# Intra-chunk score masks of the HGRN2 branch: the two directions summed on VectorE before a single output matmul

A Trainium2 kernel in raw Bass, reviewed for correctness before it was run.

## The reference

~~~python
import jax, jax.numpy as jnp
from jax import lax
import numpy as np
D_MODEL = 1024
BATCH = 1
SEQ = 256
DEPTH = 1
DEC_BATCH = 1
DEC_SEQ = 512
PAST_LEN = 128
N_META = 16
EPS = 1e-6
D_FF = 2816
SSD_D_INNER = D_MODEL
SSD_HEADDIM = 64
SSD_HEADS = SSD_D_INNER // SSD_HEADDIM
SSD_GROUPS = 4
SSD_STATE = 128
SSD_CONV = 5
SSD_CHUNK = 128
SSD_GN = SSD_GROUPS * SSD_STATE
SSD_CONV_DIM = SSD_D_INNER + 2 * SSD_GN
HG_WIDTH = D_MODEL
HG_HEADDIM = 128
HG_HEADS = HG_WIDTH // HG_HEADDIM
HG_CHUNK = 64
IN_WIDTHS = (SSD_D_INNER, SSD_CONV_DIM, 2 * SSD_HEADS, HG_WIDTH, 2 * HG_WIDTH, HG_WIDTH, HG_WIDTH, 2 * D_MODEL)
IN_COLS = sum(IN_WIDTHS)
kernel_name = 'hybrid_ssd_hgrn2_bidir_encoder'
def _split_points(widths):
    pts, acc = [], 0
    for w in widths[:-1]:
        acc += w
        pts.append(acc)
    return pts
def rmsnorm(x, w):
    xf = x.astype(jnp.float32)
    y = xf * lax.rsqrt(jnp.mean(xf * xf, axis=-1, keepdims=True) + EPS)
    return (y * w.astype(jnp.float32)).astype(x.dtype)
def swiglu(h, w_gate_up, w_down):
    g, u = jnp.split(h @ w_gate_up, 2, axis=-1)
    return (jax.nn.silu(g) * u) @ w_down
def _pad_front(u, n):
    return jnp.pad(u, [(0, 0), (n, 0)] + [(0, 0)] * (u.ndim - 2))
def _flip(u):
    return jnp.flip(u, axis=1)
def depthwise_conv_centred(u, w, bias):
    c = u.shape[-1]
    y = lax.conv_general_dilated(u, w.reshape(SSD_CONV, 1, c), window_strides=(1,),
                                 padding=[(SSD_CONV // 2, SSD_CONV // 2)],
                                 dimension_numbers=('NWC', 'WIO', 'NWC'), feature_group_count=c)
    return y + bias
def ssd_chunked(x, dt, A, Bm, Cm):
    b, T, H, P = x.shape
    G, N = Bm.shape[2], Bm.shape[3]
    Hg = H // G
    Q = SSD_CHUNK
    c = T // Q
    acs = jnp.cumsum((dt * A).reshape(b, c, Q, G, Hg), axis=2)
    xdt = (x * dt[..., None]).reshape(b, c, Q, G, Hg, P)
    Bc = Bm.reshape(b, c, Q, G, N)
    Cc = Cm.reshape(b, c, Q, G, N)
    mask = jnp.tril(jnp.ones((Q, Q), dtype=bool))[:, :, None, None]
    seg = acs[:, :, :, None] - acs[:, :, None, :]
    Lm = jnp.exp(jnp.where(mask, seg, -jnp.inf))
    CB = jnp.einsum('bctgn,bcsgn->bctsg', Cc, Bc)
    y_diag = jnp.einsum('bctsg,bctsgh,bcsghp->bctghp', CB, Lm, xdt)
    decay_to_end = jnp.exp(acs[:, :, -1:] - acs)
    states = jnp.einsum('bcsgn,bcsgh,bcsghp->bcghpn', Bc, decay_to_end, xdt)
    chunk_decay = jnp.exp(acs[:, :, -1])
    def step(h, inp):
        st, dec = inp
        return dec[..., None, None] * h + st, h
    h0 = jnp.zeros((b, G, Hg, P, N), x.dtype)
    _, prev = lax.scan(step, h0, (jnp.moveaxis(states, 1, 0), jnp.moveaxis(chunk_decay, 1, 0)))
    prev = jnp.moveaxis(prev, 0, 1)
    y_off = jnp.einsum('bctgn,bcghpn,bctgh->bctghp', Cc, prev, jnp.exp(acs))
    return (y_diag + y_off).reshape(b, T, H, P)
def hgrn2_chunked(q, k, v, logf):
    b, T, H, K = q.shape
    V = v.shape[-1]
    Q = HG_CHUNK
    c = T // Q
    q = q.reshape(b, c, Q, H, K)
    k = k.reshape(b, c, Q, H, K)
    v = v.reshape(b, c, Q, H, V)
    bcs = jnp.cumsum(logf.reshape(b, c, Q, H, K), axis=2)
    ref = bcs[:, :, Q // 2:Q // 2 + 1]
    qe = q * jnp.exp(bcs - ref)
    ke = k * jnp.exp(ref - bcs)
    mask = jnp.tril(jnp.ones((Q, Q), dtype=bool))
    A = jnp.where(mask, jnp.einsum('bcthk,bcshk->bchts', qe, ke), 0.0)
    o_intra = jnp.einsum('bchts,bcshv->bcthv', A, v)
    kv = jnp.einsum('bcshk,bcshv->bchkv', k * jnp.exp(bcs[:, :, -1:] - bcs), v)
    chunk_decay = jnp.exp(bcs[:, :, -1])
    def step(S, inp):
        upd, dec = inp
        return dec[..., None] * S + upd, S
    S0 = jnp.zeros((b, H, K, V), q.dtype)
    _, prev = lax.scan(step, S0, (jnp.moveaxis(kv, 1, 0), jnp.moveaxis(chunk_decay, 1, 0)))
    prev = jnp.moveaxis(prev, 0, 1)
    o_inter = jnp.einsum('bcthk,bchkv->bcthv', q * jnp.exp(bcs), prev)
    return (o_intra + o_inter).reshape(b, T, H, V)
def ssd_branch(z, xbc, dt_raw, conv_w, conv_b, dt_bias, a_log, d_skip, norm_w):
    f32 = jnp.float32
    b, L, _ = xbc.shape
    xbc = jax.nn.silu(depthwise_conv_centred(xbc.astype(f32), conv_w.astype(f32), conv_b.astype(f32)))
    xs = xbc[..., :SSD_D_INNER].reshape(b, L, SSD_HEADS, SSD_HEADDIM)
    Bm = xbc[..., SSD_D_INNER:SSD_D_INNER + SSD_GN].reshape(b, L, SSD_GROUPS, SSD_STATE)
    Cm = xbc[..., SSD_D_INNER + SSD_GN:].reshape(b, L, SSD_GROUPS, SSD_STATE)
    dt = jax.nn.softplus(dt_raw.astype(f32).reshape(b, L, 2, SSD_HEADS) + dt_bias.astype(f32))
    A = -jnp.exp(a_log.astype(f32))
    npad = SSD_CHUNK - N_META
    xp, Bp, Cp, dtp = (_pad_front(u, npad) for u in (xs, Bm, Cm, dt))
    y_fwd = ssd_chunked(xp, dtp[:, :, 0], A[0], Bp, Cp)
    y_bwd = _flip(ssd_chunked(_flip(xp), _flip(dtp[:, :, 1]), A[1], _flip(Bp), _flip(Cp)))
    y = (y_fwd + y_bwd)[:, npad:] + d_skip.astype(f32)[:, None] * xs
    y = y.reshape(b, L, SSD_D_INNER) * jax.nn.silu(z.astype(f32))
    return rmsnorm(y, norm_w)
def hgrn2_branch(hq, hf, hi, hg, lb, norm_w):
    f32 = jnp.float32
    b, L, _ = hq.shape
    q = jax.nn.silu(hq.astype(f32)).reshape(b, L, HG_HEADS, HG_HEADDIM)
    v = hi.astype(f32).reshape(b, L, HG_HEADS, HG_HEADDIM)
    lbf = lb.astype(f32).reshape(2, HG_HEADS, HG_HEADDIM)
    f = lbf + (1.0 - lbf) * jax.nn.sigmoid(hf.astype(f32).reshape(b, L, 2, HG_HEADS, HG_HEADDIM))
    k = 1.0 - f
    logf = jnp.log(f)
    npad = HG_CHUNK - N_META
    qp, vp, kp, lfp = (_pad_front(u, npad) for u in (q, v, k, logf))
    o_fwd = hgrn2_chunked(qp, kp[:, :, 0], vp, lfp[:, :, 0])
    o_bwd = _flip(hgrn2_chunked(_flip(qp), _flip(kp[:, :, 1]), _flip(vp), _flip(lfp[:, :, 1])))
    o = (o_fwd + o_bwd)[:, npad:]
    o = o * lax.rsqrt(jnp.mean(o * o, axis=-1, keepdims=True) + EPS) * norm_w.astype(f32).reshape(HG_HEADS, HG_HEADDIM)
    return o.reshape(b, L, HG_WIDTH) * jax.nn.silu(hg.astype(f32))
def hybrid_mixer(h, w_in, conv_w, conv_b, dt_bias, a_log, d_skip, ssd_norm, ssd_w_proj,
                 lb, hg_norm, hg_w_proj, w_out):
    proj = h @ w_in
    z, xbc, dt_raw, hq, hf, hi, hg, gates = jnp.split(proj, _split_points(IN_WIDTHS), axis=-1)
    branch_a = ssd_branch(z, xbc, dt_raw, conv_w, conv_b, dt_bias, a_log, d_skip, ssd_norm) @ ssd_w_proj
    branch_b = hgrn2_branch(hq, hf, hi, hg, lb, hg_norm) @ hg_w_proj
    ga, gb = jnp.split(jax.nn.sigmoid(gates.astype(jnp.float32)), 2, axis=-1)
    merged = ga * branch_a + gb * branch_b
    return (merged @ w_out).astype(h.dtype)
def encoder_trunk(x, meta_tokens, ffn1_norm, ffn1_w_gate_up, ffn1_w_down, mix_norm, w_in,
                  ssd_conv_w, ssd_conv_b, ssd_dt_bias, ssd_a_log, ssd_d, ssd_norm, ssd_w_proj,
                  hg_lb_table, hg_norm, hg_w_proj, w_out, ffn2_norm, ffn2_w_gate_up, ffn2_w_down,
                  final_norm):
    b = x.shape[0]
    meta = jnp.broadcast_to(meta_tokens[None].astype(x.dtype), (b, N_META, x.shape[-1]))
    h = jnp.concatenate([meta, x], axis=1)
    lb_all = jnp.cumsum(jax.nn.softmax(hg_lb_table.astype(jnp.float32), axis=1), axis=1)
    for l in range(DEPTH):
        h = h + 0.5 * swiglu(rmsnorm(h, ffn1_norm[l]), ffn1_w_gate_up[l], ffn1_w_down[l])
        h = h + hybrid_mixer(rmsnorm(h, mix_norm[l]), w_in[l], ssd_conv_w[l], ssd_conv_b[l],
                             ssd_dt_bias[l], ssd_a_log[l], ssd_d[l], ssd_norm[l], ssd_w_proj[l],
                             lb_all[:, l], hg_norm[l], hg_w_proj[l], w_out[l])
        h = h + 0.5 * swiglu(rmsnorm(h, ffn2_norm[l]), ffn2_w_gate_up[l], ffn2_w_down[l])
    return rmsnorm(h, final_norm)[:, N_META:]
def setup_inputs(seed: int = 0) -> dict:
    key = jax.random.key(seed)
    ks = jax.random.split(key, 26)
    nrm = lambda k, shape, scale: jax.random.normal(k, shape, jnp.float32) * scale
    gain = lambda k, shape: 1.0 + 0.05 * jax.random.normal(k, shape, jnp.float32)
    dt0 = jnp.exp(jax.random.uniform(ks[0], (DEPTH, 2, SSD_HEADS), jnp.float32, np.log(1e-3), np.log(1e-1)))
    return {
        'x_prompt': nrm(ks[1], (BATCH, SEQ, D_MODEL), 1.0),
        'x_sample': nrm(ks[2], (DEC_BATCH, DEC_SEQ, D_MODEL), 1.0),
        'meta_tokens': nrm(ks[3], (N_META, D_MODEL), 1.0),
        'ffn1_norm': gain(ks[4], (DEPTH, D_MODEL)),
        'ffn1_w_gate_up': nrm(ks[5], (DEPTH, D_MODEL, 2 * D_FF), D_MODEL ** -0.5),
        'ffn1_w_down': nrm(ks[6], (DEPTH, D_FF, D_MODEL), D_FF ** -0.5),
        'mix_norm': gain(ks[7], (DEPTH, D_MODEL)),
        'w_in': nrm(ks[8], (DEPTH, D_MODEL, IN_COLS), D_MODEL ** -0.5),
        'ssd_conv_w': nrm(ks[9], (DEPTH, SSD_CONV, SSD_CONV_DIM), SSD_CONV ** -0.5),
        'ssd_conv_b': nrm(ks[10], (DEPTH, SSD_CONV_DIM), 0.02),
        'ssd_dt_bias': dt0 + jnp.log(-jnp.expm1(-dt0)),
        'ssd_a_log': jnp.log(jax.random.uniform(ks[11], (DEPTH, 2, SSD_HEADS), jnp.float32, 1.0, 16.0)),
        'ssd_d': gain(ks[12], (DEPTH, SSD_HEADS)),
        'ssd_norm': gain(ks[13], (DEPTH, SSD_D_INNER)),
        'ssd_w_proj': nrm(ks[14], (DEPTH, SSD_D_INNER, D_MODEL), SSD_D_INNER ** -0.5),
        'hg_lb_table': nrm(ks[15], (2, DEPTH + 1, HG_WIDTH), 0.1),
        'hg_norm': gain(ks[16], (DEPTH, HG_WIDTH)),
        'hg_w_proj': nrm(ks[17], (DEPTH, HG_WIDTH, D_MODEL), HG_WIDTH ** -0.5),
        'w_out': nrm(ks[18], (DEPTH, D_MODEL, D_MODEL), D_MODEL ** -0.5),
        'ffn2_norm': gain(ks[19], (DEPTH, D_MODEL)),
        'ffn2_w_gate_up': nrm(ks[20], (DEPTH, D_MODEL, 2 * D_FF), D_MODEL ** -0.5),
        'ffn2_w_down': nrm(ks[21], (DEPTH, D_FF, D_MODEL), D_FF ** -0.5),
        'final_norm': gain(ks[22], (D_MODEL,)),
    }
def reference(x_prompt, x_sample, meta_tokens, ffn1_norm, ffn1_w_gate_up, ffn1_w_down, mix_norm, w_in,
              ssd_conv_w, ssd_conv_b, ssd_dt_bias, ssd_a_log, ssd_d, ssd_norm, ssd_w_proj,
              hg_lb_table, hg_norm, hg_w_proj, w_out, ffn2_norm, ffn2_w_gate_up, ffn2_w_down, final_norm):
    y_prompt = encoder_trunk(x_prompt, meta_tokens, ffn1_norm, ffn1_w_gate_up, ffn1_w_down, mix_norm, w_in,
                             ssd_conv_w, ssd_conv_b, ssd_dt_bias, ssd_a_log, ssd_d, ssd_norm, ssd_w_proj,
                             hg_lb_table, hg_norm, hg_w_proj, w_out, ffn2_norm, ffn2_w_gate_up, ffn2_w_down,
                             final_norm)
    y_sample = encoder_trunk(x_sample, meta_tokens, ffn1_norm, ffn1_w_gate_up, ffn1_w_down, mix_norm, w_in,
                             ssd_conv_w, ssd_conv_b, ssd_dt_bias, ssd_a_log, ssd_d, ssd_norm, ssd_w_proj,
                             hg_lb_table, hg_norm, hg_w_proj, w_out, ffn2_norm, ffn2_w_gate_up, ffn2_w_down,
                             final_norm)
    return (y_prompt, y_sample)
_drawn_inputs = setup_inputs
def setup_inputs(seed=0):
    import zlib
    import numpy as np
    out = dict(_drawn_inputs(seed))
    spreads = {}
    factors = {'ssd_conv_b': 3.891,
     'ssd_d': 5.606,
     'hg_lb_table': 8.0,
     'hg_norm': 4.17,
     'ffn2_norm': 3.323}
    for name, (base, spread) in spreads.items():
        noise = np.random.default_rng([zlib.crc32(name.encode()), seed]).standard_normal(out[name].shape)
        drawn = base * np.exp(spread * noise) if base else spread * noise
        out[name] = __import__('jax').numpy.asarray(drawn.astype(out[name].dtype))
    for name, factor in factors.items():
        out[name] = (out[name] * factor).astype(out[name].dtype)
    return out
~~~

## The kernel before

This version passed the check below.

Parts that the change does not touch are left out, as marked.

~~~python
from contextlib import ExitStack
import concourse.bass as bass
from concourse import mybir
P = 128
F32 = mybir.dt.float32
F32R = mybir.dt.float32r
I32 = mybir.dt.int32
ALU = mybir.AluOpType
ACT = mybir.ActivationFunctionType
D = 1024
KT = D // P
D_FF = 2816
N_META, N_P, N_S = 16, 256, 512
NT = N_META + N_P + N_S
NX = N_P + N_S
HEADS, GROUPS, HPG, STATE, PD = 16, 4, 4, 128, 64
TAPS = 5
HH = 8
EPS = 1e-6
BANK = 512
PC = 2 * BANK - NT
SPLIT = NT - BANK
# ... lines 23 to 25 left out
FF_GROUPS = [(0, 8), (8, 7), (15, 7)]
assert FF_GROUPS[-1][0] + FF_GROUPS[-1][1] == D_FF // P
CI = 2 + N_META + N_P + 2 + N_META + N_S + 2
CO = CI - (TAPS - 1)
CO_META = [0, N_META + N_P + 2]
NC = NX // P
CP = N_P // P
CO_CHUNK = [N_META + P * c + (0 if c < CP else 2 + N_META) for c in range(NC)]
META = NC
FFN_JOBS = sum(2 * n + KT for _, n in FF_GROUPS)
J_DT = FFN_JOBS
J_SSD = J_DT + 1
J_PA = J_SSD + 6 * GROUPS
J_HG = J_PA + 2 * KT
J_PB = J_HG + 5 * HH
J_WO = J_PB + 2 * KT
J_FF2 = J_WO + KT
JOBS = J_FF2 + FFN_JOBS
LOD0, LOD1 = J_SSD + 7, J_PA + 5
LODS = LOD1 - LOD0 + 1
# ... lines 46 to 63 left out
def build(nc, x_prompt, x_sample, meta_tokens, ffn1_norm, ffn1_w_gate_up, ffn1_w_down, mix_norm, w_in,
# ... lines 65 to 67 left out
    with ctx:
        def sb(name, shape, dt=F32, where=ctx):
            return where.enter_context(nc.sbuf_tensor(name, shape, dt))
        def sem(name):
            return ctx.enter_context(nc.semaphore(name))
# ... lines 73 to 82 left out
        incl = [sb(f"incl{d}", [P, P]) for d in range(2)]
        incl64 = [sb(f"incl64{d}", [P, P]) for d in range(2)]
        eps = sb("eps", [P, 1])
        lb = sb("lb", [P, 2, KT])
# ... lines 87 to 105 left out
        norm_w = {n: vec_b[:, KT * k:KT * (k + 1)] for k, n in enumerate(["ffn1", "mix", "ssd", "hg", "ffn2", "final"])}
        def scope(make):
            with ExitStack() as s:
                return make(lambda name, shape, dt=F32: sb(name, shape, dt, s))
        def ffn_mem(new, t):
            return dict(h=new(f"h{t}", [P, KT, NT]), t=new(f"gate{t}", [P, NT]), p=new(f"prod{t}", [P, NT]),
                        ah=new(f"ah{t}", [P, 8, NT], F32R), al=new(f"al{t}", [P, 8, NT], F32R),
                        io=[new(f"io{t}_{s}", [P, D]) for s in range(2)],
                        xs=new(f"xs{t}", [P, 2, D]), va=new(f"va{t}", [P, P]), vb=new(f"vb{t}", [6 * KT, P]))
        f1 = scope(lambda new: ffn_mem(new, 1))
        f2 = scope(lambda new: ffn_mem(new, 2))
        m_dt = scope(lambda new: [new(f"dtw{k}", [2 * HEADS, NT]) for k in range(7)])
        m_s = scope(lambda new: dict(
            ya=new("ya", [P, KT, NX]), _pad=new("pad_s", [P, KT * N_META]),
            ci=[new(f"ci{s}", [P, CI]) for s in range(2)], ca=new("ca", [P, CO]),
            co=[new(f"co{s}", [P, CO]) for s in range(4)], gw=new("gw", [P, TAPS + 1, 4]), gn=new("gn", [P, 2]),
            gd=new("gd", [P, HPG]), gdt=new("gdt", [P, NC, 2, HPG]), gw_t=new("gw_t", [P, NC + 1, 2, HPG]),
            gcd=new("gcd", [P, NC, 2, HPG]), gec=new("gec", [P, NC, 2, HPG]),
            gah=new("gah", [P, NC, 2, HPG]), gal=new("gal", [P, NC, 2, HPG]),
            xbt=new("xbt", [P, NC + 2, 3 * P]), xw=new("xw", [P, 4, 2 * P]),
            xdt=[[new(f"xdt{s}{d}", [P, 2 * P]) for d in range(2)] for s in range(2)],
            prev=[new(f"prev{d}", [P, NC, 2 * P]) for d in range(2)],
            rh=[new(f"rh{u}", [P, HPG, P], F32R) for u in range(3)],
            rl=[new(f"rl{u}", [P, HPG, P], F32R) for u in range(3)],
            e=[new(f"e{u}", [P, HPG, P]) for u in range(4)]))
        m_a = scope(lambda new: dict(lo=new("ya_lo", [P, KT, NX], F32R), _pad=new("pad_a", [P, KT * N_META]),
                                     ga=new("ga", [P, KT, NX]), hi=new("ya_hi", [P, KT, NX], F32R)))
        m_h = scope(lambda new: dict(
            yb=new("yb", [P, KT, NX]), _pad=new("pad_h", [P, KT * N_META]),
            s=[[new(f"s{a}{d}", [P, NT]) for d in range(2)] for a in range(2)],
            v=[new(f"v{a}", [P, NT]) for a in range(2)], k=new("k", [P, NT]), b=new("b", [P, NT]),
            q=[[new(f"q{c}{d}", [P, NT]) for c in range(4)] for d in range(2)],
            reset=new("reset", [P, NT + 1]), dec=[new(f"dec{d}", [P, 2 * NC]) for d in range(2)],
            lo=new("hlo", [P, 2, 2]), nw=new("hnw", [P, 1]), turn=new("turn", [P, NC]),
            vt=new("vt", [P, NC + 1, P]), kt=[new(f"kt{d}", [P, NC + 1, P]) for d in range(2)],
            prev=[new(f"hprev{d}", [P, 2 * NC, P]) for d in range(2)],
            am=[[new(f"am{s}{d}", [P, P]) for d in range(2)] for s in range(2)]))
        m_b = scope(lambda new: dict(lo=new("yb_lo", [P, KT, NX], F32R), _pad=new("pad_b", [P, KT * N_META]),
                                     hi=new("yb_hi", [P, KT, NX], F32R), mh=new("mh", [P, KT, NX], F32R),
                                     ml=new("ml", [P, KT, NX], F32R)))
        x_sq = f1["xs"].rearrange("p s (t k) -> p s t k", k=P)
        nb = tmp + sq
        xws = [m_s["xw"][:, n, :] for n in range(4)] + [m_s["co"][n // 3][:, 2 * P * (n % 3):2 * P * (n % 3 + 1)] for n in range(6)]
        cbm = m_s["prev"][1].rearrange("p c (d t) -> p d c t", d=2)
        yoff = m_s["prev"][0]
        zs, ys = [v[:, 0:NX] for v in sq], [v[:, 0:NX] for v in tmp]
        gate, prod = zs, ys
        back = [v[:, 0:NX] for v in (rs, acc)]
        hg, hq = zs, ys
        dif, osq = rs, acc[:, 0:NX]
        slot = [ctx.enter_context(nc.psum_tensor(f"slot{s}", [P, 2 * BANK], F32)) for s in range(2)]
        aux2 = [ctx.enter_context(nc.psum_tensor(f"aux{s}", [P, 2 * BANK], F32)) for s in range(2)]
        out_ps = slot + aux2
        aux = [aux2[b // 2][:, BANK * (b % 2):BANK * (b % 2 + 1)] for b in range(4)]
        h_spill = nc.dram_tensor("h_spill", (P, KT, NX), F32, kind="Internal").ap()
        m_spill = nc.dram_tensor("m_spill", (KT, P, NX), F32, kind="Internal").ap()
        vec_in = sem("vec_in")
        const_ok = sem("const_ok")
        vec_mm = sem("vec_mm")
        lb_sub, lb_exp, dec_ok = sem("lb_sub"), sem("lb_exp"), sem("dec_ok")
        vec_ok = sem("vec_ok")
        x_in = [sem(f"x_in{s}") for s in range(2)]
        x_mm = sem("x_mm")
        x_ok = sem("x_ok")
        raw_in = [sem(f"raw_in{s}") for s in range(2)]
        w_hi, w_lo, w_lod = sem("w_hi"), sem("w_lo"), sem("w_lod")
        dense_done = sem("dense_done")
        slot_free = [sem(f"slot_free{s}") for s in range(2)]
        a_hi_ok, a_ok = sem("a_hi_ok"), sem("a_ok")
        sq_ok, acc_ok = sem("sq_ok"), sem("acc_ok")
        norm_mm, rs_ln, rs_ok = sem("norm_mm"), sem("rs_ln"), sem("rs_ok")
        tmp_ok, xh_ok = sem("tmp_ok"), sem("xh_ok")
        xn_ok = [sem("xn_even"), sem("xn_odd")]
        spill_out, spill_in = sem("spill_out"), sem("spill_in")
        dve_step, act_step, pool_step = sem("dve_step"), sem("act_step"), sem("pool_step")
        dt_exp, dt_ok, dt_mm, dt_tok, dt_sum, dt_dec, dt_all = (
            sem(n) for n in ("dt_exp", "dt_ok", "dt_mm", "dt_tok", "dt_sum", "dt_dec", "dt_all"))
        z_ok, conv_ok, co_ok, tr_mm, tr_ok = (sem(n) for n in ("z_ok", "conv_ok", "co_ok", "tr_mm", "tr_ok"))
        gat_ok, xw_ok, up_mm, up_ok = sem("gat_ok"), sem("xw_ok"), sem("up_mm"), sem("up_ok")
        off_mm, off_ok, yoff_ok = sem("off_mm"), sem("off_ok"), sem("yoff_ok")
        rh_ok, rl_ok, seg_mm, exp_ok = sem("rh_ok"), sem("rl_ok"), sem("seg_mm"), sem("exp_ok")
        cb_mm, cbm_ok, wy_ok = sem("cb_mm"), sem("cbm_ok"), sem("wy_ok")
        xdt_ok, y_mm, yz_ok, ya_ok = sem("xdt_ok"), sem("y_mm"), sem("yz_ok"), sem("ya_ok")
        pa_hi, pa_lo = sem("pa_hi"), sem("pa_lo")
        pm_out, m_in = [sem("pm_out0"), sem("pm_out1")], [sem("m_in0"), sem("m_in1")]
        f_ok, ln_ok, bc_ok, d_ok, e_ok, k_ok, q_ok = (sem(n) for n in ("f_ok", "ln_ok", "bc_ok", "d_ok", "e_ok", "k_ok", "q_ok"))
        ht_mm, ht_ok, kv_mm, kv_ok, a_mm, am_ok, o_mm = (
            sem(n) for n in ("ht_mm", "ht_ok", "kv_mm", "kv_ok", "a_mm", "am_ok", "o_mm"))
        osq_ok, os_mm, ors_ln, ors_ok, yb_ok = (sem(n) for n in ("osq_ok", "os_mm", "ors_ln", "ors_ok", "yb_ok"))
        mg_ok, mh_ok, ml_ok = sem("mg_ok"), sem("mh_ok"), sem("ml_ok")
        out_mm, out_ok = sem("out_mm"), [sem("out_ok0"), sem("out_ok1")]
        out_done = [sem("out_done0"), sem("out_done1")]
        S_UPD = [(0, META), (0, META + 1), (1, 1), (1, 5), (0, 0), (1, 4), (0, 2), (1, 3), (0, 3), (0, 4)]
        UP_BANK = [2, 3, 0, 1, 2]
        S_UNITS = [(c, d) for c in range(NC) for d in range(2)]
        S_STEPS = [((0, 1, 2), ()), ((3, 4, 5), (0,)), ((6, 7, 8), (1, 2)), ((9, 10, 11), (3,)), ((), (4, 5))]
        Y_STEP = [1, 2, 2, 3, 4, 4]
        def wait(eng, sem_, n, v, G):
            if G[1] is not None or v + n * G[0] > 0:
                eng.wait_ge(sem_, lin(v + n * G[0], n, G[1]))
        H_BANKS = [[(0, -1)], [(1, 3), (1, 11)], [(0, 0), (0, 4), (1, 2), (1, 10)], [(0, 1), (0, 5), (1, 1), (1, 9)],
                   [(0, 2), (0, 6), (1, 8)], [(0, 7), (1, 7)], [(0, 8), (1, 6)], [(0, 9), (1, 5)], [(0, 10)]]
        H_UPD = [v for b in H_BANKS for v in b]
        H_END = [sum(map(len, H_BANKS[:u + 1])) for u in range(len(H_BANKS))]
        X_TILES = [(meta_tokens, 0, N_META, 0)] + [(x_prompt[0], P * c, P, N_META + P * c) for c in range(CP)] + \
            [(x_sample[0], P * c, P, N_META + N_P + P * c) for c in range(NC - CP)]
        FFNS = [(0, f1, 0, ffn1_w_gate_up[0], ffn1_w_down[0]), (J_FF2, f2, N_META, ffn2_w_gate_up[0], ffn2_w_down[0])]
        def ffn_groups(j0):
            out = []
            for n, (f, k) in enumerate(FF_GROUPS):
                out.append((n, f, k, j0, j0 + 2 * k))
                j0 += 2 * k + KT
            return out
        def low_ready(eng, s, n=0, i=None):
            if LOD0 <= s <= LOD1:
                eng.wait_ge(w_lod, lin(s - LOD0 + 1, n, i))
            else:
                eng.wait_ge(w_lo, lin(s + 1 - (LODS if s > LOD1 else 0), n, i))
        block = ctx.enter_context(nc.Block())
        @block.sync
        def _(sp):
            def load(src, k, s, n=0, i=None):
                if s >= 2:
                    low_ready(sp, s - 2, n, i)
# ... lines 230 to 259 left out
            W = w_in[0]
            load(W[:, DT0:DT0 + P], KT, J_DT)
            S_COLS = ((X0, 2 * P), (X0 + P, 2 * P), (B0, P), (C0, P), (Z0, 2 * P), (Z0 + P, 2 * P))
# ... lines 263 to 294 left out
        def _(pe):
            def job(k, hi, lo, c0, off, s, n=0, i=None, ready=None, late=False):
                b = s % 2
                low_ready(pe, s, n, i)
# ... lines 299 to 317 left out
            def norm_sum(n, c0):
                pe.wait_ge(acc_ok, 9 * (n + 1))
                for u, v in halves(c0):
                    mm = pe.matmul(aux2[0][:, PC + u:PC + v], ones[:, :], acc[:, u:v], start=True, stop=True)
                mm.then_inc(norm_mm, 1)
            def ffn(j0, m, c0, r, nf):
# ... lines 324 to 348 left out
            norm_sum(1, 0)
            job(KT, xh, xl, 0, 0, J_DT, ready=(xh_ok, xn_ok, KT + 1), late=True)
            dtf, daf = m_dt[5], m_dt[6]
            def dt_part():
# ... lines 353 to 360 left out
                for d in range(2):
                    pe.matmul(aux[1][:, 0:32 * NC].rearrange("p (c d h) -> p c d h", d=2, h=HEADS)[:, :, d, :],
                              strict[d][:, :].bitcast(F32), da_t[:, 0:NC, d, :], start=True, stop=True, skip_group_check=True)
                pe.matmul(aux[1][:, 192:384], ones[:, :], da_t[:, 0:NC, :, :], start=True, stop=True, skip_group_check=True)
                for d in range(2):
                    pe.matmul(aux[2][:, 0:32 * NC].rearrange("p (c d h) -> p c d h", d=2, h=HEADS)[:, :, d, :],
                              incl[d][:, :], da_t[:, 0:NC, d, :], start=True, stop=True, skip_group_check=True)
                pe.matmul(aux[1][0:N_META, 384:400], strict[0][0:N_META, 0:N_META].bitcast(F32), da_t[0:N_META, META, 0, :],
                          start=True, stop=True, skip_group_check=True).then_inc(dt_sum, 1)
            def ssd_turn(G):
                wait(pe, co_ok, 4, 3, G)
# ... lines 372 to 379 left out
            def ssd_states(G):
                wait(pe, yz_ok, 2 * NC, 0, G)
                wait(pe, tr_ok, NC + 2, NC + 2, G)
                for n, (d, c) in enumerate(S_UPD):
# ... lines 384 to 388 left out
                    mm = pe.matmul(aux[UP_BANK[n // 2]][:, h:h + 2 * P], m_s["xbt"][0:k, q, 2 * P:3 * P], xws[n][0:k, :],
                                   start=True, stop=True)
                    if n % 2:
                        mm.then_inc(up_mm, 1)
# ... lines 393 to 395 left out
                for c in range(NC):
                    t = CO_CHUNK[c]
                    mm = pe.matmul(aux[2 + c // 4][:, P * (c % 4):P * (c % 4 + 1)], m_s["co"][2][:, t:t + P], m_s["co"][3][:, t:t + P],
                                   start=True, stop=True)
                mm.then_inc(cb_mm, 1)
                for c in range(NC):
# ... lines 402 to 404 left out
                    for d in range(2):
                        if not (d == 1 and c in (CP - 1, NC - 1)):
                            mm = pe.matmul(aux[c % 2][:, 2 * P * d:2 * P * (d + 1)], m_s["co"][3][:, t:t + P], m_s["prev"][d][:, c, :],
                                           start=True, stop=True)
                    mm.then_inc(off_mm, 1)
            def ssd_step(k, G):
# ... lines 411 to 423 left out
                for c in outs:
# ... lines 425 to 428 left out
                    for q in range(2):
                        h = 2 * P * (c % 2) + P * q
                        pe.matmul(aux[3][:, h:h + P], yoff[:, c, P * q:P * (q + 1)], ident[:, :], start=True, stop=False,
                                  skip_group_check=True)
                        for hh in (2 * q, 2 * q + 1):
                            for d in range(2):
                                mm = pe.matmul(aux[3][PD * (hh % 2):PD * (hh % 2 + 1), h:h + P], m_s["xdt"][c % 2][d][:, PD * hh:PD * (hh + 1)],
                                               m_s["e"][(2 * c + d) % 4][:, hh, :], start=False, stop=(d == 1), skip_group_check=True)
                if outs:
                    mm.then_inc(y_mm, 1)
# ... lines 439 to 450 left out
            with pe.Fori(0, GROUPS - 1) as g:
                G, N = (0, g), (1, g)
# ... lines 453 to 477 left out
            def hg_turn(j, i=None):
# ... lines 479 to 481 left out
                pe.wait_ge(yb_ok, lin(j, 2, i))
                for n, (v, blocks) in enumerate(((m_h["v"][s], (0, 1, 2, 3)), (m_h["v"][s], (4, 5, META)),
                                                 (m_h["q"][0][3], (0, 1, 2, 3)), (m_h["q"][0][3], (4, 5, META)),
                                                 (m_h["q"][1][3], (0, 1, 2, 3)), (m_h["q"][1][3], (4, 5)))):
                    if n >= 4:
                        pe.wait_ge(ht_ok, lin(6 * j + n - 3, 12, i))
                    for q, c in enumerate(blocks):
                        k, t = (N_META, 0) if c == META else (P, N_META + P * c)
                        mm = pe.transpose(aux[n % 4][0:k, P * q:P * (q + 1)], v[:, t:t + k], ident[:, :])
                    mm.then_inc(ht_mm, 1)
            def hg_states(j, first, last, i=None):
                pe.wait_ge(ht_ok, lin(6 * j + 6, 12, i))
                for u in range(first, last):
                    if u >= 4:
                        pe.wait_ge(kv_ok, lin(len(H_UPD) * j + H_END[u - 4], 2 * len(H_UPD), i))
                    for q, (d, c) in enumerate(H_BANKS[u]):
                        r0, r1, p = (0, N_META, META) if c < 0 else (64 * (c % 2), 64 * (c % 2) + 64, c // 2)
                        mm = pe.matmul(aux[u % 4][:, P * q:P * (q + 1)], m_h["kt"][d][r0:r1, p, :], m_h["vt"][r0:r1, p, :],
                                       start=True, stop=True)
                    mm.then_inc(kv_mm, 1)
            def hg_outputs(j, i=None):
                def within(p):
                    if p < 2:
                        pe.wait_ge(kv_ok, lin(len(H_UPD) * j + H_END[(5, 8)[p]], 2 * len(H_UPD), i))
                    else:
                        pe.wait_ge(am_ok, lin(12 * j + 2 * (p - 1), 24, i))
                    t = N_META + P * p
                    for d in range(2):
                        mm = pe.matmul(aux[1 - p % 2][:, P * d:P * (d + 1)], m_h["q"][d][2][:, t:t + P], m_h["q"][d][1][:, t:t + P],
                                       start=True, stop=True)
                    mm.then_inc(a_mm, 1)
                pe.wait_ge(q_ok, lin(4 * (j + 1), 8, i))
                within(0)
                for p in range(NC):
                    if p + 1 < NC:
                        within(p + 1)
                    pe.wait_ge(am_ok, lin(12 * j + 2 * p + 2, 24, i))
                    out = aux2[1][:, 2 * P + P * p:2 * P + P * (p + 1)]
                    for d in range(2):
                        pe.matmul(out, m_h["vt"][:, p, :], m_h["am"][p % 2][d][:, :], start=(d == 0), stop=False,
                                  skip_group_check=True)
                    for u in range(2):
                        c, t = 2 * p + u, N_META + P * p + 64 * u
                        for d in range(2):
                            if d == 1 and c in (2 * CP - 1, 2 * NC - 1):
                                continue
                            mm = pe.matmul(out[:, 64 * u:64 * u + 64], m_h["prev"][d][:, c, :], m_h["q"][d][0][:, t:t + 64],
                                           start=False, stop=True, skip_group_check=True)
                    mm.then_inc(o_mm, 1)
            def hg_sums(j, i=None):
                pe.wait_ge(osq_ok, lin(j + 1, 2, i))
                for u, v in halves(N_META):
                    mm = pe.matmul(aux2[0][:, PC + u:PC + v], ones[:, :], osq[:, u - N_META:v - N_META], start=True, stop=True)
                mm.then_inc(os_mm, 1)
            def hg_step(j, i=None):
                hg_job(j + 1, 0, i)
                hg_turn(j, i)
                hg_job(j + 1, 1, i)
                hg_states(j, 0, 4, i)
                hg_job(j + 1, 2, i)
                hg_states(j, 4, len(H_BANKS), i)
                hg_outputs(j, i)
                hg_job(j + 1, 3, i)
                hg_sums(j, i)
                hg_job(j + 1, 4, i)
            for c in range(5):
                hg_job(0, c)
            with pe.Fori(0, HH // 2 - 1) as i:
                hg_step(0, i)
                hg_step(1, i)
            hg_step(HH - 2)
            job(KT, xh, xl, N_META, 0, J_PB)
            hg_turn(HH - 1)
            hg_states(HH - 1, 0, len(H_BANKS))
            hg_outputs(HH - 1)
            job(KT, xh, xl, N_META, 0, J_PB + 1)
            hg_sums(HH - 1)
# ... lines 559 to 582 left out
        def _(act):
# ... lines 584 to 605 left out
            def down(m, c0, s, r, last):
                def pair(s, i, end=False):
                    for c in range(2):
                        if not (end and c == 1):
# ... lines 610 to 615 left out
                if s + KT == JOBS:
                    with act.Fori(0, KT // 2 - 1) as i:
                        pair(s, i)
                    pair(s + KT - 2, None, True)
                else:
                    with act.Fori(0, KT // 2) as i:
# ... lines 622 to 704 left out
            with act.Fori(0, GROUPS - 1) as g:
                G, N = (0, g), (1, g)
# ... lines 707 to 751 left out
            def hg_exps(j, d, i=None):
                q, b = m_h["q"][d], m_h["b"]
                act.wait_ge(bc_ok, lin(2 * j + d + 1, 4, i))
                act.wait_ge(o_mm, lin(NC * j, 2 * NC, i))
                act.activation(q[0][:, N_META:], b[:, N_META:], ACT.Exp).then_inc(e_ok, 1)
                act.wait_ge(d_ok, lin(2 * (2 * j + d) + 1, 8, i))
# ... lines 758 to 772 left out
            def hg_turn(j, i=None):
                vt, kt = m_h["vt"], m_h["kt"]
                for n, (dst, c, m) in enumerate(((vt, 0, 0), (vt, 4, 1), (kt[0], 0, 0), (kt[0], 4, 1), (kt[1], 0, 0), (kt[1], 4, 0))):
                    act.wait_ge(ht_mm, lin(6 * j + n + 1, 12, i))
                    k = 4 if c == 0 else 2
                    ins = act.activation(dst[:, c:c + k, :], aux[n % 4][:, 0:P * k].rearrange("p (c k) -> p c k", k=P), ACT.Copy)
                    if m:
                        ins = act.activation(dst[0:N_META, META, :], aux[n % 4][0:N_META, 2 * P:3 * P], ACT.Copy)
                    ins.then_inc(ht_ok, 1)
            def hg_squares(j, i=None):
                act.wait_ge(o_mm, lin(NC * (j + 1), 2 * NC, i))
                act.wait_ge(yb_ok, lin(j, 2, i))
                act.activation(osq, aux2[1][:, PC + N_META:], ACT.Square).then_inc(osq_ok, 1)
            def hg_rms(j, i=None):
# ... lines 787 to 790 left out
                act.activation(osq, osq, ACT.Exp, scale=-0.5).then_inc(ors_ok, 1)
            def hg_step(j, i=None, scan=True):
                n, s = j + 1, J_HG + 5 * (j + 1)
                split(s + 1, 10, i)
# ... lines 795 to 816 left out
            act.wait_ge(pm_out[1], 16 * (KT // 2))
            hg_step(-1, scan=False)
            with act.Fori(0, HH // 2 - 1) as i:
                hg_step(0, i)
# ... lines 821 to 839 left out
            with act.Fori(1, KT // 2) as i:
# ... lines 841 to 847 left out
                merged(1, i)
            down(f2, N_META, J_WO, 3, True)
            rms(3, N_META)
            normed(2, N_META)
# ... lines 852 to 859 left out
        def _(dve):
# ... lines 861 to 986 left out
            U = len(S_UPD)
# ... lines 988 to 1094 left out
            with dve.Fori(0, GROUPS - 1) as g:
                G, N = (0, g), (1, g)
# ... lines 1097 to 1104 left out
                low(J_SSD + 6 + 5, 6, g)
                scan_vectors(N)
                gates(S_STEPS[4][1], G)
                weighted(G)
                ssd_states(N, J_SSD + 6 + 6)
                own.leave(GROUPS - 1)
            for k in range(5):
                decays(k, last)
                low(J_PA + 1 + k, 0, None)
                gates(S_STEPS[k][1], last)
                masked(k, last)
            weighted(last)
            def low_parts(m, src, base):
                for t in range(KT):
                    dve.wait_ge(pa_hi, base + t + 1)
                    dve.tensor_tensor(m["lo"][:, t, :], src[:, t, :], m["hi"][:, t, :].bitcast(F32), ALU.subtract).then_inc(pa_lo, 1)
            low_parts(m_a, m_s["ya"], 0)
            dve.wait_ge(rs_ok, 3)
            with dve.Fori(0, KT // 2) as i:
                own.enter(i, 2)
                for c in range(2):
                    j = J_PA + KT + c
                    ga = m_a["ga"][:, bass.ds(i * 2 + c, 1), :]
                    dve.wait_ge(slot_free[(J_PA + c) % 2], lin((J_PA + c) // 2 + 1, 1, i))
                    one(dve.tensor_tensor(ga, ga, rs[:, N_META:], ALU.mult))
                    dve.wait_ge(dense_done, lin(j + 1, 2, i))
                    dve.wait_ge(pm_out[c], lin(0, 16, i))
                    dve.tensor_tensor(prod[c], ga, slot[j % 2][:, PC + N_META:], ALU.mult).then_inc(slot_free[j % 2], 1)
                own.leave(KT // 2)
            q_, k_, b_, s_ = m_h["q"], m_h["k"], m_h["b"], m_h["s"]
            main = lambda v: v[:, N_META:N_META + NX].rearrange("p (c t) -> p c t", t=64)
            dve.wait_ge(dense_done, J_HG)
            for v in (m_h["reset"][:, :],):
                one(dve.memset(v, 1.0))
            own.add(dve.memset(m_h["reset"][:, 0:1], 0.0))
            one(dve.memset(m_h["reset"][:, N_META::64], 0.0))
            for v in m_h["am"]:
                for d in range(2):
                    own.add(dve.memset(v[d][:, :], 0.0))
            own.wait()
            def of(j, i):
                return slice(j, j + 1) if i is None else bass.ds(i * 2 + j, 1)
            def hg_gates(j, d, i=None):
                jj, f, c0 = J_HG + 5 * j + d, s_[j % 2][d], N_META * d
                if j or d:
                    dve.wait_ge(k_ok, lin(2 * (2 * j + d), 8, i))
                own.add(dve.tensor_copy(m_h["lo"][:, d, 0:1], oml[:, d, of(j, i)]))
                own.add(dve.tensor_copy(m_h["lo"][:, d, 1:2], lb[:, d, of(j, i)]))
                own.wait()
                dve.wait_ge(slot_free[jj % 2], lin(jj // 2 + 1, 5, i))
                one(dve.tensor_scalar(f[:, c0:], f[:, c0:], m_h["lo"][:, d, 0:1], m_h["lo"][:, d, 1:2], ALU.mult, ALU.add))
                dve.tensor_scalar(k_[:, c0:], f[:, c0:], -1.0, 1.0, ALU.mult, ALU.add).then_inc(f_ok, 1)
            def hg_sums(j, d, i=None):
                w = lambda sem_, v, n: dve.wait_ge(sem_, lin(v, 2 * n, i))
                f = s_[j % 2][d]
                w(ln_ok, 2 * j + d + 1, 2)
                if d == 0:
                    o, r, l = b_[:, :], m_h["reset"][:, 0:NT], f[:, :]
                else:
                    o, r, l = b_[:, N_META:][:, ::-1], m_h["reset"][:, N_META + 1:][:, ::-1], f[:, N_META:][:, ::-1]
                dve.tensor_tensor_scan(o, r, l, 0.0, ALU.mult, ALU.add).then_inc(bc_ok, 1)
                w(bc_ok, 2 * j + d + 1, 2)
                if j or d:
                    w(e_ok, 4 * (2 * j + d) - 1, 8)
                mid, end = (32, 63) if d == 0 else (31, 0)
                dve.tensor_tensor(main(dif), main(b_), main(b_)[:, :, mid:mid + 1].broadcast_to([P, 2 * NC, 64]),
                                  ALU.subtract).then_inc(d_ok, 1)
                if d == 0:
                    own.add(dve.tensor_tensor(f[:, 0:N_META], b_[:, N_META - 1:N_META].broadcast_to([P, N_META]), b_[:, 0:N_META],
                                              ALU.subtract))
                dve.tensor_tensor(main(f), main(b_)[:, :, end:end + 1].broadcast_to([P, 2 * NC, 64]), main(b_),
                                  ALU.subtract).then_inc(d_ok, 1)
            def hg_keys(j, d, i=None):
                w = lambda sem_, v, n: dve.wait_ge(sem_, lin(v, 2 * n, i))
                c0, end = N_META * d, 63 if d == 0 else 0
                w(e_ok, 4 * (2 * j + d) + 1, 8)
                if j:
                    w(kv_ok, len(H_UPD) * j, len(H_UPD))
                dve.tensor_copy(m_h["dec"][d][:, :], main(q_[d][0])[:, :, end]).then_inc(dec_ok, 1)
                w(e_ok, 4 * (2 * j + d) + 3, 8)
                w(f_ok, 2 * j + d + 1, 2)
                dve.tensor_tensor(q_[d][2][:, N_META:], q_[d][2][:, N_META:], k_[:, N_META:], ALU.mult).then_inc(k_ok, 1)
                w(e_ok, 4 * (2 * j + d) + 4, 8)
                dve.tensor_tensor(q_[d][3][:, c0:], q_[d][3][:, c0:], k_[:, c0:], ALU.mult).then_inc(k_ok, 1)
            def hg_states(j, first, last, i=None):
                w = lambda sem_, v, n: dve.wait_ge(sem_, lin(v, 2 * n, i))
                U, prev, dec = len(H_UPD), m_h["prev"], m_h["dec"]
                w(dec_ok, 2 * (j + 1), 2)
                if j:
                    w(o_mm, NC * j, NC)
                for u, q, (d, c) in ((u, q, v) for u in range(first, last) for q, v in enumerate(H_BANKS[u])):
                    up = aux[u % 4][:, P * q:P * (q + 1)]
                    w(kv_mm, len(H_BANKS) * j + u + 1, len(H_BANKS))
                    if c < 0:
                        own.add(dve.tensor_copy(prev[0][:, 0, :], up))
                        ins = dve.tensor_copy(prev[0][:, 2 * CP, :], up)
                    elif d == 1 and c in (2 * CP - 1, 2 * NC - 1):
                        ins = dve.tensor_copy(prev[1][:, c - 1, :], up)
                    else:
                        before = (0, -1) if d == 0 and c in (0, 2 * CP) else (d, c - 1 if d == 0 else c + 1)
                        w(kv_ok, U * j + H_UPD.index(before) + 1, U)
                        ins = dve.scalar_tensor_tensor(prev[d][:, c + 1 if d == 0 else c - 1, :], prev[d][:, c, :], dec[d][:, c:c + 1], up,
                                                       ALU.mult, ALU.add)
                    ins.then_inc(kv_ok, 1)
            def hg_masks(j, i=None):
                w = lambda sem_, v, n: dve.wait_ge(sem_, lin(v, 2 * n, i))
                own.wait()
                for p in range(NC):
                    w(a_mm, NC * j + p + 1, NC)
                    if p >= 2:
                        w(o_mm, NC * j + p - 1, NC)
                    own.add(dve.tensor_copy(m_h["turn"][:, p:p + 1], ones[:, 0:1]))
                    for d in range(2):
                        dve.copy_predicated(m_h["am"][p % 2][d][:, :], incl64[d][:, :].bitcast(I32),
                                            aux[1 - p % 2][:, P * d:P * (d + 1)]).then_inc(am_ok, 1)
            def hg_out(j, i=None):
                if j:
                    dve.wait_ge(yb_ok, lin(j, 2, i))
                own.add(dve.tensor_copy(m_h["nw"][:, :], norm_w["hg"][:, of(j, i)]))
                own.wait()
                dve.wait_ge(ors_ok, lin(j + 1, 2, i))
                yj = m_h["yb"][:, j, :] if i is None else m_h["yb"][:, bass.ds(i * 2 + j, 1), :]
                one(dve.scalar_tensor_tensor(yj, aux2[1][:, PC + N_META:], m_h["nw"][:, 0:1], osq, ALU.mult, ALU.mult))
                jj = J_HG + 5 * j + 4
                dve.wait_ge(slot_free[jj % 2], lin(jj // 2 + 1, 5, i))
                dve.tensor_tensor(yj, yj, hg[j % 2], ALU.mult).then_inc(yb_ok, 1)
            def hg_step(j, i=None, scan=True):
                hg_gates(j + 1, 0, i)
                hg_sums(j + 1, 0, i)
                if scan:
                    hg_states(j, 0, len(H_BANKS), i)
                    hg_masks(j, i)
                hg_keys(j + 1, 0, i)
                hg_gates(j + 1, 1, i)
                if scan:
                    hg_out(j, i)
                hg_sums(j + 1, 1, i)
                hg_keys(j + 1, 1, i)
            hg_step(-1, scan=False)
            with dve.Fori(0, HH // 2 - 1) as i:
                own.enter(i, 2 * (4 + 2 + 1 + 3 + NC))
                hg_step(0, i)
                hg_step(1, i)
                own.leave(HH // 2 - 1)
            hg_step(HH - 2)
            hg_states(HH - 1, 0, len(H_BANKS))
            hg_masks(HH - 1)
            hg_out(HH - 1)
            low_parts(m_b, m_h["yb"], KT)
            with dve.Fori(0, KT // 2) as i:
                for c in range(2):
                    j = J_PB + 2 + c
# ... lines 1257 to 1268 left out
            dve.wait_ge(spill_in, 16)
            down(f2, N_META, J_WO, 3, True, 1.0)
            normed(f2["h"], "ffn2", 3, 2, N_META)
            ffn(J_FF2, f2, N_META, 4, D_FF // P)
# ... lines 1273 to 1282 left out
        def _(pool):
# ... lines 1284 to 1296 left out
            for d in range(2):
# ... lines 1298 to 1301 left out
                own.add(pool.affine_select(out=incl[d][:, :], in_=src, compare_op=ALU.is_ge, fill=0.0, base=0,
                                           pattern=[[sg, P]], channel_multiplier=-sg))
                own.add(pool.affine_select(out=incl64[d][:, :], in_=src, compare_op=ALU.is_ge, fill=0.0, base=0,
                                           pattern=[[sg, P]], channel_multiplier=-sg))
            own.wait()
            own.add(pool.memset(incl64[0][0:64, 64:P], 0.0))
            own.add(pool.memset(incl64[1][64:P, 0:64], 0.0))
            own.wait()
            pool.memset(eps[:, :], EPS).then_inc(const_ok, 1)
# ... lines 1311 to 1356 left out
            with pool.Fori(0, GROUPS - 1) as g:
                G, N = (0, g), (1, g)
# ... lines 1359 to 1412 left out
_INS = ["x_prompt", "x_sample", "meta_tokens", "ffn1_norm", "ffn1_w_gate_up", "ffn1_w_down", "mix_norm", "w_in",
        "ssd_conv_w", "ssd_conv_b", "ssd_dt_bias", "ssd_a_log", "ssd_d", "ssd_norm", "ssd_w_proj", "hg_lb_table",
        "hg_norm", "hg_w_proj", "w_out", "ffn2_norm", "ffn2_w_gate_up", "ffn2_w_down", "final_norm"]
_OUTS = [(1, 256, 1024), (1, 512, 1024)]
def kernel(**inputs):
# ... lines 1418 to 1420 left out
    from concourse.bass_utils import run_bass_kernel_spmd as _run
    nc = _bacc.Bacc("TRN2", target_bir_lowering=False, num_devices=1)
    arrays, args = {}, []
    for name in _INS:
        a = _np.ascontiguousarray(inputs[name])
        arrays[f"in_{name}"] = a
        args.append(nc.dram_tensor(f"in_{name}", a.shape, _mybir.dt.from_np(a.dtype), kind="ExternalInput").ap())
    for n, shape in enumerate(_OUTS):
        args.append(nc.dram_tensor(f"out_{n}", shape, _mybir.dt.float32, kind="ExternalOutput").ap())
# ... lines 1430 to 1433 left out
~~~

## The change

The masked intra-chunk scores of the forward and backward directions multiply the same values `vt[:, p, :]`, so the two fp32 matmuls per block can become one. VectorE still masks each direction into a zeroed `am[d]`, then adds the two into a double-buffered `as[p % 2]` and signals `as_ok`. TensorE waits for that signal and issues one matmul that opens the accumulation group. The SBUF footprint stays the same because `am` loses its second copy and `as` takes its place.

~~~diff
--- before.py
+++ after.py
@@ -138,9 +138,9 @@
             reset=new("reset", [P, NT + 1]), dec=[new(f"dec{d}", [P, 2 * NC]) for d in range(2)],
             lo=new("hlo", [P, 2, 2]), nw=new("hnw", [P, 1]), turn=new("turn", [P, NC]),
             vt=new("vt", [P, NC + 1, P]), kt=[new(f"kt{d}", [P, NC + 1, P]) for d in range(2)],
             prev=[new(f"hprev{d}", [P, 2 * NC, P]) for d in range(2)],
-            am=[[new(f"am{s}{d}", [P, P]) for d in range(2)] for s in range(2)]))
+            am=[new(f"am{d}", [P, P]) for d in range(2)], **{"as": [new(f"as{s}", [P, P]) for s in range(2)]}))
         m_b = scope(lambda new: dict(lo=new("yb_lo", [P, KT, NX], F32R), _pad=new("pad_b", [P, KT * N_META]),
                                      hi=new("yb_hi", [P, KT, NX], F32R), mh=new("mh", [P, KT, NX], F32R),
                                      ml=new("ml", [P, KT, NX], F32R)))
         x_sq = f1["xs"].rearrange("p s (t k) -> p s t k", k=P)
@@ -188,10 +188,10 @@
         xdt_ok, y_mm, yz_ok, ya_ok = sem("xdt_ok"), sem("y_mm"), sem("yz_ok"), sem("ya_ok")
         pa_hi, pa_lo = sem("pa_hi"), sem("pa_lo")
         pm_out, m_in = [sem("pm_out0"), sem("pm_out1")], [sem("m_in0"), sem("m_in1")]
         f_ok, ln_ok, bc_ok, d_ok, e_ok, k_ok, q_ok = (sem(n) for n in ("f_ok", "ln_ok", "bc_ok", "d_ok", "e_ok", "k_ok", "q_ok"))
-        ht_mm, ht_ok, kv_mm, kv_ok, a_mm, am_ok, o_mm = (
-            sem(n) for n in ("ht_mm", "ht_ok", "kv_mm", "kv_ok", "a_mm", "am_ok", "o_mm"))
+        ht_mm, ht_ok, kv_mm, kv_ok, a_mm, am_ok, as_ok, o_mm = (
+            sem(n) for n in ("ht_mm", "ht_ok", "kv_mm", "kv_ok", "a_mm", "am_ok", "as_ok", "o_mm"))
         osq_ok, os_mm, ors_ln, ors_ok, yb_ok = (sem(n) for n in ("osq_ok", "os_mm", "ors_ln", "ors_ok", "yb_ok"))
         mg_ok, mh_ok, ml_ok = sem("mg_ok"), sem("mh_ok"), sem("ml_ok")
         out_mm, out_ok = sem("out_mm"), [sem("out_ok0"), sem("out_ok1")]
         out_done = [sem("out_done0"), sem("out_done1")]
@@ -514,13 +514,11 @@
                 within(0)
                 for p in range(NC):
                     if p + 1 < NC:
                         within(p + 1)
-                    pe.wait_ge(am_ok, lin(12 * j + 2 * p + 2, 24, i))
+                    pe.wait_ge(as_ok, lin(6 * j + p + 1, 12, i))
                     out = aux2[1][:, 2 * P + P * p:2 * P + P * (p + 1)]
-                    for d in range(2):
-                        pe.matmul(out, m_h["vt"][:, p, :], m_h["am"][p % 2][d][:, :], start=(d == 0), stop=False,
-                                  skip_group_check=True)
+                    pe.matmul(out, m_h["vt"][:, p, :], m_h["as"][p % 2][:, :], start=True, stop=False, skip_group_check=True)
                     for u in range(2):
                         c, t = 2 * p + u, N_META + P * p + 64 * u
                         for d in range(2):
                             if d == 1 and c in (2 * CP - 1, 2 * NC - 1):
@@ -1137,11 +1135,10 @@
             for v in (m_h["reset"][:, :],):
                 one(dve.memset(v, 1.0))
             own.add(dve.memset(m_h["reset"][:, 0:1], 0.0))
             one(dve.memset(m_h["reset"][:, N_META::64], 0.0))
-            for v in m_h["am"]:
-                for d in range(2):
-                    own.add(dve.memset(v[d][:, :], 0.0))
+            for d in range(2):
+                own.add(dve.memset(m_h["am"][d][:, :], 0.0))
             own.wait()
             def of(j, i):
                 return slice(j, j + 1) if i is None else bass.ds(i * 2 + j, 1)
             def hg_gates(j, d, i=None):
@@ -1214,10 +1211,12 @@
                     if p >= 2:
                         w(o_mm, NC * j + p - 1, NC)
                     own.add(dve.tensor_copy(m_h["turn"][:, p:p + 1], ones[:, 0:1]))
                     for d in range(2):
-                        dve.copy_predicated(m_h["am"][p % 2][d][:, :], incl64[d][:, :].bitcast(I32),
+                        dve.copy_predicated(m_h["am"][d][:, :], incl64[d][:, :].bitcast(I32),
                                             aux[1 - p % 2][:, P * d:P * (d + 1)]).then_inc(am_ok, 1)
+                    w(am_ok, 12 * j + 2 * p + 2, 12)
+                    dve.tensor_tensor(m_h["as"][p % 2][:, :], m_h["am"][0][:, :], m_h["am"][1][:, :], ALU.add).then_inc(as_ok, 1)
             def hg_out(j, i=None):
                 if j:
                     dve.wait_ge(yb_ok, lin(j, 2, i))
                 own.add(dve.tensor_copy(m_h["nw"][:, :], norm_w["hg"][:, of(j, i)]))
~~~

## The check

The check is the build for the chip, then a run in the instruction-level simulator with its race detector on. The run must end, and the outputs must be finite and agree with the reference within bounds. The ways it can end:

A. it passes
B. a data race: two accesses to the same memory (SBUF, PSUM or DRAM) that nothing orders, a PSUM bank conflict among them
C. a semaphore race: a wait that different increments can meet, or an increment or clear that is not ordered with a wait and can change what the wait sees
D. deadlock or hang: instructions wait on each other for ever, whether the build finds the cycle, the simulator stops, or the run times out
E. NaN or inf turns up in an output or on the way
F. wrong values: finite, but they differ from the reference by more than the check allows
G. a read of memory that was never written or still holds another tile's data, or an access out of bounds
H. the build refuses the kernel: no space, an operand or instruction that the hardware rules do not allow, or a check of the builder such as low-precision accumulation
I. the chip stops the program with an error

## The review, before the run

**`am[d]`, used again on every block (the doubtful place).** Before the change the score buffer was `am[p % 2][d]`. Its reader was TensorE, and `w(o_mm, NC * j + p - 1, NC)` ordered that read before the rewrite. Now there is one `am[d]` for all six blocks, and its reader is VectorE's own `tensor_tensor(m_h["as"][p % 2] ...)`. Block p+1 rewrites `am[0]` with `copy_predicated`; only the one-column `turn` copy stands between.

The waits that VectorE passes between the add of block p and that rewrite, taking j = 0 and p = 2, are:
- `a_mm` ≥ 5 comes from `within(4)`. For p = 3, TensorE's loop order puts `within(4)` before the `as_ok` wait of block 3. However, VectorE's block 3 needs only `a_mm` ≥ 4, from `within(3)`, which is issued before TensorE waits for `as_ok` of block 2. `within(3)` itself waits for `am_ok` ≥ 4, the masks of block 1.
- `o_mm` ≥ 2 is output block 1, which needs `as_ok` ≥ 2, the add of block 1.
- `am_ok` ≥ 6 was passed before the add of block 2 and covers the two masked copies, not that add.

Nothing VectorE waits on follows the add of block 2, whose `as_ok` would reach 3. The read of `am` by that add and the write by the next `copy_predicated` are ordered by VectorE program order alone. The p = 0 to p = 1 step is the same, with no `o_mm` wait at all.

The surrounding code does not lean on program order for reuse. `hg_gates` waits for `k_ok` before rewriting `k_`, which only VectorE reads. `hg_keys` waits for `kv_ok` before rewriting `dec`. `turn` has a separate column per block. The Trainium skill's VectorE page calls a same-engine read-after-write without a semaphore unsafe, but it says nothing of the reverse order. The open question is therefore whether the detector accepts program order for a write after a read.

**Read after write on `am`.** `w(am_ok, 12 * j + 2 * p + 2, 12)` covers both masked copies before the add. The same wait orders successive writes of `am`. Safe.

**`as[p % 2]`.** VectorE writes it; TensorE reads it after `as_ok` ≥ 6j+p+1. For p ≥ 2, reuse waits until output p−2 is finished. Across heads, `hg_out` waits for `ors_ok`, which follows the squares and hence every `o_mm` of that head. Safe, including loop trips in which `if j` is false.

**Counts.** `as_ok` gets 6 per head and 12 per two-head trip, matching `lin(6 * j + p + 1, 12, i)`. `am_ok` still gets 12 per head and 24 per trip, so `within`'s waits hold. The `own.enter` total is unchanged because the add does not use `own`.

**Deadlock.** TensorE issues `within(0)` and `within(1)` before its first `as_ok` wait. VectorE needs `a_mm` 1 and 2 for blocks 0 and 1. Block 2 needs output 0, which needs only the first add. The chain advances.

**PSUM.** The single matmul keeps `start=True`, so it opens the group as `d == 0` did; the state terms still accumulate with `start=False`. The score banks `aux[1 - p % 2]` are still released by `am_ok`. The add touches SBUF only. Safe.

**Initialisation and shapes.** Both `am` tiles are zeroed and `own.wait()` follows. The mask for each d never changes, so masked-off cells stay 0. `as` is fully written before use. Four [P, P] tiles replace four, so the layout does not grow. Both inputs of the add start at partition 0.

**Numerics.** (A0 + A1)·v replaces A0·v + A1·v in fp32. The diagonal belongs to both masks and is summed correctly. The difference is rounding.

The least trusted place is the rewrite of `am[d]` at block p+1 against the add of block p. A wait on `as_ok`, or a second copy of `am`, would close it.

A 35%, B 57%, C 2%, D 2%, E 0.5%, F 1.5%, G 0.5%, H 1%, I 0.5%

Forecast: B

## The result

The version failed with a data race.

~~~text
RaceCondition: Single-core race (core 0)
WRITE(am0) without proper synchronization with prior op READ(am0) which is DVE instruction #692, but this WRITE is only synchronized with DVE instructions through #691.
Prior Instruction I-9531 : DVE TensorTensor wait:S[am_ok]>=R[DVE_tmp_9528] out=[dt.float32@as0_set:[[128, 128], [1, 128]]] in=[dt.float32@am0_set:[[128, 128], [1, 128]], dt.float32@am1_set:[[128, 128], [1, 128]]] op=AluOpType.add  update:S[as_ok]++1
Current Instruction I-9536 : DVE CopyPredicated out=[dt.float32@am0_set:[[128, 128], [1, 128]]] in=[dt.int32@incl640_set:[[128, 128], [1, 128]], dt.float32@aux0_set:[[1024, 128], [1, 128]]]  update:S[am_ok]++1
~~~

## The repair

A later version passed the same check. Against the failing version:

~~~diff
--- before.py
+++ after.py
@@ -133,19 +133,19 @@
         m_h = scope(lambda new: dict(
             yb=new("yb", [P, KT, NX]), _pad=new("pad_h", [P, KT * N_META]),
             s=[[new(f"s{a}{d}", [P, NT]) for d in range(2)] for a in range(2)],
             v=[new(f"v{a}", [P, NT]) for a in range(2)], k=new("k", [P, NT]), b=new("b", [P, NT]),
             q=[[new(f"q{c}{d}", [P, NT]) for c in range(4)] for d in range(2)],
             reset=new("reset", [P, NT + 1]), dec=[new(f"dec{d}", [P, 2 * NC]) for d in range(2)],
             lo=new("hlo", [P, 2, 2]), nw=new("hnw", [P, 1]), turn=new("turn", [P, NC]),
             vt=new("vt", [P, NC + 1, P]), kt=[new(f"kt{d}", [P, NC + 1, P]) for d in range(2)],
             prev=[new(f"hprev{d}", [P, 2 * NC, P]) for d in range(2)],
-            am=[new(f"am{d}", [P, P]) for d in range(2)], **{"as": [new(f"as{s}", [P, P]) for s in range(2)]}))
+            am=[[new(f"am{s}{d}", [P, P]) for d in range(2)] for s in range(2)], both=[new(f"both{s}", [P, P]) for s in range(2)]))
         m_b = scope(lambda new: dict(lo=new("yb_lo", [P, KT, NX], F32R), _pad=new("pad_b", [P, KT * N_META]),
                                      hi=new("yb_hi", [P, KT, NX], F32R), mh=new("mh", [P, KT, NX], F32R),
                                      ml=new("ml", [P, KT, NX], F32R)))
         x_sq = f1["xs"].rearrange("p s (t k) -> p s t k", k=P)
         nb = tmp + sq
         xws = [m_s["xw"][:, n, :] for n in range(4)] + [m_s["co"][n // 3][:, 2 * P * (n % 3):2 * P * (n % 3 + 1)] for n in range(6)]
         cbm = m_s["prev"][1].rearrange("p c (d t) -> p d c t", d=2)
         yoff = m_s["prev"][0]
         zs, ys = [v[:, 0:NX] for v in sq], [v[:, 0:NX] for v in tmp]
@@ -511,19 +511,19 @@
                                        start=True, stop=True)
                     mm.then_inc(a_mm, 1)
                 pe.wait_ge(q_ok, lin(4 * (j + 1), 8, i))
                 within(0)
                 for p in range(NC):
                     if p + 1 < NC:
                         within(p + 1)
                     pe.wait_ge(as_ok, lin(6 * j + p + 1, 12, i))
                     out = aux2[1][:, 2 * P + P * p:2 * P + P * (p + 1)]
-                    pe.matmul(out, m_h["vt"][:, p, :], m_h["as"][p % 2][:, :], start=True, stop=False, skip_group_check=True)
+                    pe.matmul(out, m_h["vt"][:, p, :], m_h["both"][p % 2][:, :], start=True, stop=False, skip_group_check=True)
                     for u in range(2):
                         c, t = 2 * p + u, N_META + P * p + 64 * u
                         for d in range(2):
                             if d == 1 and c in (2 * CP - 1, 2 * NC - 1):
                                 continue
                             mm = pe.matmul(out[:, 64 * u:64 * u + 64], m_h["prev"][d][:, c, :], m_h["q"][d][0][:, t:t + 64],
                                            start=False, stop=True, skip_group_check=True)
                     mm.then_inc(o_mm, 1)
             def hg_sums(j, i=None):
@@ -1130,20 +1130,21 @@
                     dve.tensor_tensor(prod[c], ga, slot[j % 2][:, PC + N_META:], ALU.mult).then_inc(slot_free[j % 2], 1)
                 own.leave(KT // 2)
             q_, k_, b_, s_ = m_h["q"], m_h["k"], m_h["b"], m_h["s"]
             main = lambda v: v[:, N_META:N_META + NX].rearrange("p (c t) -> p c t", t=64)
             dve.wait_ge(dense_done, J_HG)
             for v in (m_h["reset"][:, :],):
                 one(dve.memset(v, 1.0))
             own.add(dve.memset(m_h["reset"][:, 0:1], 0.0))
             one(dve.memset(m_h["reset"][:, N_META::64], 0.0))
-            for d in range(2):
-                own.add(dve.memset(m_h["am"][d][:, :], 0.0))
+            for v in m_h["am"]:
+                for d in range(2):
+                    own.add(dve.memset(v[d][:, :], 0.0))
             own.wait()
             def of(j, i):
                 return slice(j, j + 1) if i is None else bass.ds(i * 2 + j, 1)
             def hg_gates(j, d, i=None):
                 jj, f, c0 = J_HG + 5 * j + d, s_[j % 2][d], N_META * d
                 if j or d:
                     dve.wait_ge(k_ok, lin(2 * (2 * j + d), 8, i))
                 own.add(dve.tensor_copy(m_h["lo"][:, d, 0:1], oml[:, d, of(j, i)]))
                 own.add(dve.tensor_copy(m_h["lo"][:, d, 1:2], lb[:, d, of(j, i)]))
@@ -1206,22 +1207,22 @@
             def hg_masks(j, i=None):
                 w = lambda sem_, v, n: dve.wait_ge(sem_, lin(v, 2 * n, i))
                 own.wait()
                 for p in range(NC):
                     w(a_mm, NC * j + p + 1, NC)
                     if p >= 2:
                         w(o_mm, NC * j + p - 1, NC)
                     own.add(dve.tensor_copy(m_h["turn"][:, p:p + 1], ones[:, 0:1]))
                     for d in range(2):
-                        dve.copy_predicated(m_h["am"][d][:, :], incl64[d][:, :].bitcast(I32),
+                        dve.copy_predicated(m_h["am"][p % 2][d][:, :], incl64[d][:, :].bitcast(I32),
                                             aux[1 - p % 2][:, P * d:P * (d + 1)]).then_inc(am_ok, 1)
                     w(am_ok, 12 * j + 2 * p + 2, 12)
-                    dve.tensor_tensor(m_h["as"][p % 2][:, :], m_h["am"][0][:, :], m_h["am"][1][:, :], ALU.add).then_inc(as_ok, 1)
+                    dve.tensor_tensor(m_h["both"][p % 2][:, :], m_h["am"][p % 2][0][:, :], m_h["am"][p % 2][1][:, :], ALU.add).then_inc(as_ok, 1)
             def hg_out(j, i=None):
                 if j:
                     dve.wait_ge(yb_ok, lin(j, 2, i))
                 own.add(dve.tensor_copy(m_h["nw"][:, :], norm_w["hg"][:, of(j, i)]))
                 own.wait()
                 dve.wait_ge(ors_ok, lin(j + 1, 2, i))
                 yj = m_h["yb"][:, j, :] if i is None else m_h["yb"][:, bass.ds(i * 2 + j, 1), :]
                 one(dve.scalar_tensor_tensor(yj, aux2[1][:, PC + N_META:], m_h["nw"][:, 0:1], osq, ALU.mult, ALU.mult))
                 jj = J_HG + 5 * j + 4
~~~

## Which parts matter

Each of these was run through the same check:

- only the part of the repair at lines 1139 to 1140 (from `for d in range(2):`) of the failing version: was refused by the build ("IndexError: too many indices for AP: access pattern is 1-dimensional, but 2 were indexed /   line 1430, in kernel: build(nc, *args) /   line 857, in build: @block.vector")
- only the part of the repair at lines 1215 to 1218 (from `dve.copy_predicated(m_h["am"][d][:, :], incl64[d][:, :].bitcast(I32),`) of the failing version: was refused by the build ("IndexError: too many indices for AP: access pattern is 1-dimensional, but 2 were indexed /   line 857, in build: @block.vector /   line 1245, in _: hg_step(0, i)")

## Why

**The fault.** The change drops one of the two copies of `am`. `hg_masks` now writes `dve.copy_predicated(m_h["am"][d][:, :], ...` on every block. The reader is VectorE itself, in `dve.tensor_tensor(m_h["as"][p % 2][:, :], m_h["am"][0][:, :], m_h["am"][1][:, :], ALU.add)`. So block p+1 overwrites what the add of block p reads, and no wait covers that add.

In block p+1 VectorE passes two waits before its first masked copy:
- The `a_mm` wait is met by `within(p + 1)`. TensorE issues that before it waits for `as_ok` of block p.
- The `o_mm` wait exists only for block numbers of 2 or more. In block p+1 it asks for `NC * j + p`, the completion of output block p−1, which implies the add of block p−1 and not that of block p.

That `o_mm` wait fitted a buffer reused every second block. The change shortened the reuse distance of `am` to one block and left the wait alone. Only the VectorE queue order remained, and the detector does not accept it.

**The message.** The prior instruction is the add: it reads `am0` and `am1`, writes `as0` and raises `as_ok`. Writing `as0` means p is even, and the register in its `am_ok` wait places it in a loop body. The current instruction is the masked copy into `am0`, the d = 0 copy of the following block. "Only synchronized with DVE instructions through #691" fits the wait `w(am_ok, 12 * j + 2 * p + 2, 12)`: it covers the two masked copies issued just before the add, and the add, #692, is the first instruction beyond it. The operand `aux0` does not show the parity of the block, since `aux[0]` and `aux[1]` both lie in that tensor.

**The repair.** Three edits act together: the allocation returns to `am[s][d]`, the masked copies write `m_h["am"][p % 2][d]`, and the add reads `m_h["am"][p % 2][0]` and `[1]`. The write that follows the add of block p on the same copy is now in block p+2. There the unchanged `w(o_mm, NC * j + p - 1, NC)` asks for p+1 outputs, so output p is finished. Output p waited for `as_ok` ≥ 6j+p+1, which only the add of block p completes.

Between heads, `hg_out` waits for `ors_ok`. That follows the squares, which wait for all six outputs of the head. The order is real, so this cures the race and does not merely silence the check.

The memset loop takes no part in ordering. It is needed because the second copy also relies on zeros in its masked-off cells. Renaming `as` to `both` is unrelated.

**Runs of parts.** The memset part alone and the copy-and-add part alone were each refused by the build with an `IndexError`, because `am` was still a flat list of two tensors. They show that neither edit stands without the allocation edit. They do not test the ordering.

**Not settled.** The message does not say which even block or which head it met. `am1` has the same missing order by the code, but the run stopped at `am0`. Keeping one copy and waiting for `as_ok` of block p−1 before the masked copies of block p should also cure it (not run).

## On a chip

Nothing shown settles whether a chip would go wrong. The Trainium skill's VectorE page reports stale data for a same-engine read after a write with no semaphore, and says that one intervening VectorE instruction removed it; it reports no case of a later instruction's write overtaking an earlier instruction's read. Here the order is write after read and the `turn` copy lies between, so the shown evidence is only the checker's objection.

## The review in hindsight

The review was right. The deciding step was to list every wait between the add of block p and the next masked copy and to conclude "Nothing VectorE waits on follows the add of block 2". It also noted that the kernel elsewhere waits before reuse even on one engine, which fits its forecast that the detector would reject program order. Of its two proposed cures, the second copy of `am` is the one that passed; the wait on `as_ok` was not run.

One real flaw is in the list itself. It opens with "`a_mm` ≥ 5 comes from `within(4)`" as a wait passed on the way to block 3, while `w(a_mm, NC * j + p + 1, NC)` gives 4 there. The same bullet corrects this two sentences later and the conclusion does not depend on it.

## What to carry to other kernels

When a double buffer is cut to one copy, recount every wait that protected its reuse: a wait that covers the use two blocks back is one block short for a buffer rewritten on every block. When the reader of a buffer moves to another engine, follow the new reader's completion semaphore to the next writer; the old wait may no longer reach it. In hand-synchronised code, order a write after a read on the same engine with a semaphore too, since this detector did not accept VectorE's queue order for it here.
